# A change to a kernel

A Trainium2 kernel in raw Bass. Each change is traced through the code before it is run; then its result is given, and at the end why.

## The inputs

From the reference program:

~~~python
D_MODEL = 1024
BATCH = 1
SEQ = 1024
DEPTH = 1
GRID_W = 64
CTX_LEN = 256
D_MIX = D_MODEL
HG_WIDTH = D_MIX // 2
HG_HEAD_DIM = 128
HG_HEADS = HG_WIDTH // HG_HEAD_DIM
HG_EXPAND = 128
HG_KDIM = HG_HEADS * HG_EXPAND
POOL_WIDTH = D_MIX - HG_WIDTH
POOL_WINDOWS = (2, 4, 8, 16)
POOL_GROUP = POOL_WIDTH // len(POOL_WINDOWS)
IN_COLS = 2 * HG_KDIM + HG_KDIM + 2 * HG_WIDTH + POOL_WIDTH
CHUNK = 64
N_EXPERTS = 32
TOP_K = 4
D_FF = D_MODEL
SWIGLU_LIMIT = 7.0
SWIGLU_ALPHA = 1.702
MOE_BLOCK = 128
EPS = 1e-6
kernel_name = "hybrid_hgrn2_pool_moe_dit_block"
_drawn_inputs = setup_inputs
def setup_inputs(seed: int = 0) -> dict:
    key = jax.random.key(seed)
    ks = jax.random.split(key, 26)
    L, D, E, F = DEPTH, D_MODEL, N_EXPERTS, D_FF
    nrm = lambda k, s, sc: jax.random.normal(k, s, jnp.float32) * sc
    return {
        "x": nrm(ks[0], (BATCH, SEQ, D), 1.0),
        "c": nrm(ks[1], (BATCH, D), 1.0),
        "ctx": nrm(ks[2], (BATCH, CTX_LEN, D), 1.0),
        "c_ctx": nrm(ks[3], (D,), 1.0),
        "w_ada": nrm(ks[4], (L, D, 6 * D), 0.5 / math.sqrt(D)),
        "b_ada": nrm(ks[5], (L, 6 * D), 0.02),
        "g_pre_mix": 1.0 + nrm(ks[6], (L, D), 0.02),
        "g_post_mix": 1.0 + nrm(ks[7], (L, D), 0.02),
        "g_pre_ffn": 1.0 + nrm(ks[8], (L, D), 0.02),
        "g_post_ffn": 1.0 + nrm(ks[9], (L, D), 0.02),
        "w_in": nrm(ks[10], (L, D, IN_COLS), 1.0 / math.sqrt(D)),
        "w_out": nrm(ks[11], (L, D_MIX, D), 1.0 / math.sqrt(D_MIX)),
        "hgrn_lb_logits": nrm(ks[12], (L + 1, 2, HG_KDIM), 0.1),
        "hgrn_norm": 1.0 + nrm(ks[13], (L, HG_WIDTH), 0.02),
        "pool_w": nrm(ks[14], (L, len(POOL_WINDOWS), POOL_GROUP, POOL_GROUP), 1.0 / math.sqrt(POOL_GROUP)),
        "pool_scale": 1.0 + nrm(ks[15], (L, POOL_WIDTH), 0.1),
        "w_router": nrm(ks[16], (L, D, E), 1.0 / math.sqrt(D)),
        "b_router": nrm(ks[17], (L, E), 0.01),
        "w_gate": nrm(ks[18], (L, E, D, F), 1.0 / math.sqrt(D)),
        "b_gate": nrm(ks[19], (L, E, F), 0.01),
        "w_up": nrm(ks[20], (L, E, D, F), 1.0 / math.sqrt(D)),
        "b_up": nrm(ks[21], (L, E, F), 0.01),
        "w_down": nrm(ks[22], (L, E, F, D), 1.0 / math.sqrt(F)),
        "b_down": nrm(ks[23], (L, E, D), 0.01),
    }
def setup_inputs(seed=0):
    import zlib
    import numpy as np
    out = dict(_drawn_inputs(seed))
    spreads = {}
    factors = {'ctx': 6.955,
     'c_ctx': 8.0,
     'g_pre_mix': 3.838,
     'g_post_mix': 3.349,
     'g_post_ffn': 8.0,
     'hgrn_lb_logits': 8.0,
     'hgrn_norm': 5.713,
     'b_router': 3.001,
     'b_gate': 8.0,
     'b_up': 8.0,
     'b_down': 8.0}
    for name, (base, spread) in spreads.items():
        noise = np.random.default_rng([zlib.crc32(name.encode()), seed]).standard_normal(out[name].shape)
        drawn = base * np.exp(spread * noise) if base else spread * noise
        out[name] = __import__('jax').numpy.asarray(drawn.astype(out[name].dtype))
    for name, factor in factors.items():
        out[name] = (out[name] * factor).astype(out[name].dtype)
    return out
~~~

## The kernel

This version passes the check below. Parts that the changes do not touch are left out, as marked.

~~~python
from contextlib import ExitStack
import concourse.bass as bass
from concourse import mybir
ALU = mybir.AluOpType
ACT = mybir.ActivationFunctionType
AX_X = mybir.AxisListType.X
F32 = mybir.dt.float32
BF16 = mybir.dt.bfloat16
U32 = mybir.dt.uint32
I32 = mybir.dt.int32
P = 128
KIB = 1024
# ... lines 13 to 15 left out
TOP_K = 4
# ... lines 17 to 20 left out
BLOCK = 128
HALF_BLOCK = 64
FAR = 8192.0
def hybrid_block_kernel(nc, x, c, ctx_tok, c_ctx, w_ada, b_ada, g_pre_mix, g_post_mix, g_pre_ffn,
                        g_post_ffn, w_in, w_out, lb_logits, hgrn_norm, pool_w, pool_scale, w_router,
                        b_router, w_gate, b_gate, w_up, b_up, w_down, b_down, out):
    SEQ, D = x.shape[1], x.shape[2]
    CTX = ctx_tok.shape[1]
    KT = D // P
    TL, TC = SEQ // P, CTX // P
# ... lines 31 to 33 left out
    NE = w_router.shape[2]
    GRID_H = SEQ // GRID_W
    NG = len(WINDOWS)
    HALF = D // 2
# ... lines 38 to 42 left out
    with ExitStack() as st:
        def sem(name):
            return st.enter_context(nc.semaphore(name))
        def region(lo, hi):
            at = [16512 + int(lo * KIB)]
            def take(name, *shape, dt=F32, parts=P):
                n = 2 if dt == BF16 else 4
                for s in shape:
                    n *= s
                t = nc.alloc_sbuf_tensor_at(name, [parts, *shape], dt, offset=at[0])
                at[0] += (n + 31) // 32 * 32
                assert at[0] <= 16512 + hi * KIB, name
                return t
            return take
        ps = st.enter_context(nc.psum_tensor("ps", [P, 8, 512], F32))
        xn_dram = nc.dram_tensor("xn_rows", [SEQ, D], F32).ap()
        y_dram = nc.dram_tensor("y_rows", [SEQ + 2 * P, D], F32).ap()
# ... lines 60 to 63 left out
        box = [region(48, 56)("box0", 2048), region(132, 140)("box1", 2048)]
# ... lines 65 to 78 left out
        q_s, o_tok = r("q_sig", SEQ), r("o_tok", TL, P)
        r = region(108, 132)
# ... lines 81 to 83 left out
        q_raw = r("q_raw", SEQ)
        r = region(165, 191)
        states = [r("s_fwd", TL + 1, P), r("s_bwd", TL + 1, P)]
        k_mix = r("k_mix", SEQ)
        kT_sb = [k_mix[:, 0:512], k_mix[:, 512:1024]]
        att, v_tok, sig_g = r("att", TL, P), r("v_tok", NT, P), r("sig_g", TL, P)
        pw_sb = region(191, 193)("pw_sb", NG, P)
        wo_sb = region(0, 32)("w_out", KT, D)
        x1 = region(108, 140)("x1", TL, D)
        r = region(141, 165)
        hx2T = [r("hx2T0", KT, P), r("hx2T1", KT, P)]
# ... lines 95 to 105 stand in the diff
        cnt, many, end_e, is_it = r("cnt", NE), r("many", NE, TL), r("end_e", NE), r("is_it", NE)
        by_e, of_e = r("by_e", 3, NE), r("of_e", 3, NE)
        of_it, tab_it, first_it = r("of_it", 3), r("tab_it", 3), r("first_it", 2)
# ... lines 109 to 115 stand in the diff
        r = region(0, 64)
# ... lines 117 to 123 stand in the diff
        r = region(161, 181)
        gate_sb, up_sb, sig_sb, _, yrow = (r(n, D) for n in ("gate_sb", "up_sb", "sig_sb", "gap", "yrow"))
        r = region(189, 193)
        pos, rtab = r("pos", TL, NE), r("rtab", TL, NE)
        iota_b, cnt_t = r("iota_b", BLOCK), r("cnt_t", GRID_W)
        r = region(193, 206.84375)
        ident, ones, vecT = r("ident", P), r("ones", P), r("vecT", 120)
# ... lines 131 to 135 left out
        wr_sb, br_sb = r("wr_sb", KT, NE), r("br_sb", NE, parts=1)
        masks = r("masks", LEVELS, P)
        cnt_c, cnt_r = r("cnt_c", NG, GRID_W), r("cnt_r", NG, GRID_H)
        iota_e, upper_bf, ones_bf = r("iota_e", NE), r("upper_bf", P, dt=BF16), r("ones_bf", P, dt=BF16)
# ... lines 140 to 244 left out
        XPARTS = ((0, 4, 0), (4, 4, 0), (TL, TC, 1))
        XGROUPS = [(k, t0, nt, s) for t0, nt, s in XPARTS for k in range(KT)]
# ... lines 247 to 250 left out
        vec_in, x_in, misc_in = sem("vec_in"), [sem(f"x_in{k}") for k in range(3)], sem("misc_in")
        ring_in = [sem(f"ring_in{s}") for s in range(len(ring))]
        consts, passed = sem("consts"), sem("passed")
        pool_chain, dve_chain, act_chain = sem("pool_chain"), sem("dve_chain"), sem("act_chain")
        vec_psum, vec_sb, cond_sig, cond_ready, lb_ready = (
            sem(n) for n in ("vec_psum", "vec_sb", "cond_sig", "cond_ready", "lb_ready"))
        lb_diff = sem("lb_diff")
        ada_psum, mod_ready = sem("ada_psum"), sem("mod_ready")
        sq_done, var_ready, root_ready = sem("sq_done"), sem("var_ready"), sem("root_ready")
        xn_ready = sem("xn_ready")
        xt0_psum, xt0_act, xt0_dve = sem("xt0_psum"), sem("xt0_act"), sem("xt0_dve")
        hx_act, hx_dve = sem("hx_act"), sem("hx_dve")
        proj_psum, proj_evac = sem("proj_psum"), sem("proj_evac")
        qk_ready, mix_keys, lev_psum, lev_put = (sem(n) for n in ("qk_ready", "mix_keys", "lev_psum", "lev_put"))
        diag_psum, diag_put = sem("diag_psum"), sem("diag_put")
        kT_psum, kT_ready, u_psum, state_ready = sem("kT_psum"), sem("kT_ready"), sem("u_psum"), sem("state_ready")
        o_psum, o_ready = sem("o_psum"), sem("o_ready")
        box_used = sem("box_used")
        gated = sem("gated")
        wo_in, x1_in, brow_in = sem("wo_in"), sem("x1_in"), sem("brow_in")
        diag_ready, zeros_set = sem("diag_ready"), sem("zeros_set")
        yx_psum, yx_used, xn2_ready, xt2_psum, xt2_ready = (
            sem(n) for n in ("yx_psum", "yx_used", "xn2_ready", "xt2_psum", "xt2_ready"))
        xn2_out, y_in = [sem(f"xn2_out{k}") for k in range(2)], [sem(f"y_in{t}") for t in range(TL)]
        logit_psum, pieces = sem("logit_psum"), sem("pieces")
        top_diff, top_exp, mask_ready, cum_ready, pos_psum = (
            sem(n) for n in ("top_diff", "top_exp", "mask_ready", "cum_ready", "pos_psum"))
        diag_tab, tab_psum, tables, logit_read = (sem(n) for n in ("diag_tab", "tab_psum", "tables", "logit_read"))
        gu_in, dn_in = [[sem(f"{m}_in{k}") for k in range(KT)] for m in ("gu", "dn")]
        sel_ready, sel_psum, idx_ready, ids_ready = (
            sem(n) for n in ("sel_ready", "sel_psum", "idx_ready", "ids_ready"))
        xg_in, xT_psum, xT_ready = sem("xg_in"), sem("xT_psum"), sem("xT_ready")
# ... lines 283 to 293 stand in the diff
            return eng.value_load(int_e[0:1, bass.ds(m, 1)], min_val=0, max_val=NE - 1)
        def item_variant(eng, m):
            return eng.value_load(int_v[0:1, bass.ds(m, 1)], min_val=0, max_val=1)
        def last_item_of(eng, e):
            return eng.value_load(int_last[0:1, bass.ds(e, 1)], min_val=0, max_val=ITEMS - 1)
        def rows_of(w, e, k):
            return w[bass.ds(e, 1), :, k, :].rearrange("o p n -> p (o n)")
        def apart(eng):
            eng.sem_inc(passed, 1)
        def cols(w):
            return w[0].rearrange("(k p) n -> p k n", p=P)
        def chunk_is_used(eng, n):
            eng.wait_ge(proj_psum, chunks[n][1])
        block = st.enter_context(nc.Block())
        @block.sync
        def _(sp):
# ... lines 310 to 315 left out
            for k, (t0, nt, _) in enumerate(XPARTS):
                src = x[0] if t0 < TL else ctx_tok[0]
                lo = t0 % TL * P
                sp.dma_start(x_all[:, t0:t0 + nt, :], src[lo:lo + nt * P, :].rearrange("(t p) d -> p t d", p=P)
# ... lines 320 to 324 left out
            sp.dma_start(wr_sb[:], w_router[0].rearrange("(k p) e -> p k e", p=P)).then_inc(misc_in, 16)
            sp.dma_start(br_sb[:], b_router).then_inc(misc_in, 16)
            sp.wait_ge(consts, 3)
            sp.dma_start(pw_sb[:], pool_w[0].rearrange("g c d -> c g d")).then_inc(misc_in, 16)
            for n in range(KT + 2, len(chunks)):
                chunk_is_used(sp, n - 3)
                ring_load(n)
            sp.wait_ge(proj_psum, last_hx)
            for k in range(KT):
                sp.dma_start(wo_sb[:, k, :], w_out[0, k * P:(k + 1) * P, :]).then_inc(wo_in, 16)
            sp.wait_ge(qk_ready, 16 * (HEADS - 1) + 2)
            sp.wait_ge(diag_psum, 2 * HEADS)
            sp.wait_ge(box_used, NG)
# ... lines 338 to 344 stand in the diff
                sp.dma_start(wgt[2][:, k, :], W_DOWN[0, :, k, :]).then_inc(dn_in[k], 16)
            for t in range(TL):
# ... lines 347 to 352 stand in the diff
            sp.wait_ge(tables, 1)
            n_last = last_item(sp)
            with sp.Fori(0, NE - 1) as e:
                last = last_item_of(sp, e)
                for k in range(KT):
                    sp.wait_ge(gu_used, last * KT + (k + 1))
                    sp.dma_start(wgt[0][:, k, :], rows_of(W_GATE, e + 1, k)).then_inc(gu_in[k], 16)
                    sp.dma_start(wgt[1][:, k, :], rows_of(W_UP, e + 1, k)).then_inc(gu_in[k], 16)
            sp.wait_ge(y_added, n_last * 32 + 16 * (Y_ZERO + 2))
            for t in range(TL):
                sp.dma_start(y_all[:, t, :], y_dram[t * P:(t + 1) * P, :]).then_inc(y_in[t], 16)
            for t in range(TL):
                if t in FIN_POOL:
                    sp.wait_ge(fin_pool, FIN_POOL.index(t) + 1)
                else:
                    sp.wait_ge(fin_dve, sum(u not in FIN_POOL for u in range(t + 1)))
                sp.dma_start(out[0, t * P:(t + 1) * P, :], x1[:, t, :]).then_inc(out_done, 16)
            sp.wait_ge(out_done, 16 * TL)
        @block.gpsimd
        def _(pool):
            count = [0]
            def link(ins):
                count[0] += 1
                ins.then_inc(pool_chain, 1)
                pool.wait_ge(pool_chain, count[0])
            G = nc.gpsimd
            G.memset(box[0][:], 0.0).then_inc(zeros_set, 1)
# ... lines 380 to 422 left out
            for _ in range(P // NE - 1):
                link(G.tensor_scalar(part_t[:], part_e[:], float(NE), float(-NE), ALU.is_ge, ALU.mult))
# ... lines 425 to 429 left out
            G.iota(row_add[:, 0, 1:2], pattern=[[0, 1]], base=2 * (SEQ + P), channel_multiplier=2,
                   allow_small_or_imprecise_dtypes=True)
            link(G.iota(row_add[:, 0, 0:1], pattern=[[0, 1]], base=0, channel_multiplier=1,
                        allow_small_or_imprecise_dtypes=True))
            link(G.tensor_scalar(row_add[:, 0, 0:1], row_add[:, 0, 0:1], float(HALF_BLOCK), None, ALU.is_ge))
# ... lines 435 to 448 stand in the diff
            link(G.tensor_copy(bias_pc[NE:2 * NE], bias_rows[NE:2 * NE]))
            link(G.tensor_copy(bias_pc[2 * NE:3 * NE], bias_rows[2 * NE:3 * NE]))
            link(G.tensor_tensor(bias_rows[2 * NE:3 * NE], bias_rows[2 * NE:3 * NE], bias_pc[2 * NE:3 * NE],
                                 ALU.subtract))
            G.tensor_copy(bias_pc[2 * NE:3 * NE], bias_rows[2 * NE:3 * NE]).then_inc(pieces, 1)
            for k in range(2):
                pool.wait_ge(xn2_out[k], 16 * TL // 2)
# ... lines 456 to 464 left out
            def scatter(m):
                pool.wait_ge(y_added, m * 32 + 16 * Y_ZERO)
# ... lines 467 to 472 left out
                for h in range(2):
                    G.indirect_dma_start(y_halves, bass.IndirectOffsetOnAxis(ap=sidx_cur[:, h:h + 1], axis=0),
                                         yrow[:, h * HALF:(h + 1) * HALF], None, compute_op=ALU.add
# ... lines 476 to 481 stand in the diff
            scatter(n_last)
            pool.wait_ge(xg_in, n_last * 16 + 48)
            for t in FIN_POOL:
# ... lines 485 to 487 left out
        def _(act):
            A = nc.scalar
            count = [0]
            def link(ins):
                count[0] += 1
                ins.then_inc(act_chain, 1)
                act.wait_ge(act_chain, count[0])
            def root(n, lo, hi):
                act.wait_ge(var_ready, n + 1)
                A.activation(rs_s[:, lo:hi], rs_v[:, lo:hi], ACT.Sqrt).then_inc(root_ready, 1)
# ... lines 498 to 505 left out
            A.activation(sigc[:], vecT[:, V_C:V_C + 2 * KT], ACT.Sigmoid).then_inc(cond_sig, 1)
            act.wait_ge(lb_diff, 1)
            A.activation(lbT[:, 0, :], lbd[:], ACT.Sigmoid)
            A.activation(lbT[:, 1, :], lbd[:], ACT.Sigmoid, scale=-1.0).then_inc(lb_ready, 1)
            def evacuate(us):
                for ui in us:
# ... lines 512 to 514 left out
                    if kind == "a":
# ... lines 516 to 518 left out
                        A.copy(ada_rows[:, ai % 2, :], b[:, 0:QW]).then_inc(proj_evac, 1)
                    elif kind == "v":
# ... lines 521 to 523 left out
                        if t < TL:
                            A.copy(v_tok[:, t, :], b[:, 0:P])
                            A.activation(sig_g[:, t, :], b[:, P:2 * P], ACT.Sigmoid).then_inc(proj_evac, 1)
                        else:
                            A.copy(v_tok[:, t, :], b[:, 0:P]).then_inc(proj_evac, 1)
                    elif kind == "f":
                        h, d, part = a[:3]
# ... lines 531 to 536 left out
                    elif kind == "q":
                        h, _, part = a[:3]
# ... lines 539 to 541 left out
                        A.copy(q_raw[:, part * 512:part * 512 + 512], b).then_inc(proj_evac, 1)
                    elif kind == "u":
                        g, part = a[:2]
                        A.copy(mixT[:, HEADS + g, part * 512:part * 512 + 512], b).then_inc(proj_evac, 1)
# ... lines 546 to 555 left out
                    elif kind == "gain":
                        k, half = a[:2]
                        A.copy(gain[k][:, half * HALF:(half + 1) * HALF], b).then_inc(proj_evac, 1)
            def squares(k):
                t0, nt, _ = XPARTS[k]
# ... lines 561 to 567 left out
            def turned(part):
                for g in range(part * KT, (part + 1) * KT, 2):
                    k, t0, nt, _ = XGROUPS[g]
                    act.wait_ge(xt0_psum, g + 1)
                    A.copy(hxT[:, k, t0 * P:(t0 + nt) * P], ps[:, 3 + g % 4, 0:nt * P]).then_inc(xt0_act, 1)
# ... lines 573 to 583 left out
            for g in range(0, len(XGROUPS), 2):
                k, t0, nt, s = XGROUPS[g]
# ... lines 586 to 599 left out
            for h in range(HEADS):
# ... lines 601 to 608 left out
                for j, (d, lo, hi) in enumerate(BATCHES):
# ... lines 610 to 612 left out
                    A.copy(kT_sb[j % 2][:, 0:(hi - lo) * P], ps[:, 5, 0:(hi - lo) * P]).then_inc(kT_ready, 1)
# ... lines 614 to 624 left out
            def transposed_tile(t):
# ... lines 626 to 631 left out
                last.then_inc(xt2_ready, 1)
            def exponents(t):
                act.wait_ge(top_diff, t + 1)
                A.activation(w_route[:, t, :], w_route[:, t, :], ACT.Exp, accum_out=w_sum[:, t:t + 1]
                             ).then_inc(top_exp, 1)
            for t in range(TL):
                b = YX_BANK[t % 2]
                act.wait_ge(yx_psum, t + 1)
                A.activation(wide_t[:], ps[:, b:b + 2, :].rearrange("p a n -> p (a n)"), ACT.Square,
# ... lines 641 to 644 left out
                act.wait_ge(yx_used, t + 1)
                if t >= 2:
                    act.wait_ge(xn2_out[t % 2], 16 * (t // 2))
                    act.wait_ge(xt2_psum, t - 1)
                A.activation(xn_t[t % 2][:], x1[:, t, :], ACT.Square, accum_out=ssq[:, 0:1]).then_inc(sq_done, 1)
                root(ROOT_YX + 1 + 2 * t, 0, 1)
                if t >= 3:
                    exponents(t - 3)
                    A.activation(rs_s[:, 39:40], ones[:, 0:1], ACT.Sqrt)
# ... lines 654 to 659 stand in the diff
                    for k in range(4 * half, 4 * half + 4):
                        last = A.activation(xT[:, k, :], ps[:, 6 + half, (k % 4) * P:(k % 4 + 1) * P], ACT.Identity,
                                            bias=mod[:, 3 * KT + k, 0:1], scale=A2[:, k:k + 1])
                last.then_inc(xT_ready, 1)
            def sigmoid(m):
                act.wait_ge(gate_ready, m + 1)
                A.activation(sig_sb[:], gate_sb[:], ACT.Sigmoid, scale=SWIGLU_ALPHA).then_inc(sig_ready, 1)
            def weighted_rows(m):
                act.wait_ge(d_used, m * KT + KT)
                act.wait_ge(idx_ready, m + 1)
                act.wait_ge(y_added, m * 32 + 16 * Y_ZERO)
                apart(act)
                A.activation(yrow[:], ps[:, 4:6, :].rearrange("p a n -> p (a n)"), ACT.Copy,
                             scale=w_tab[:, bass.ds(m, 1)]).then_inc(yr_ready, 1)
            act.wait_ge(tables, 1)
# ... lines 675 to 680 stand in the diff
                sigmoid(i + 1)
                rows_transposed(i + 2)
                for k in range(KT):
                    act.wait_ge(d_used, i * KT + (k + 1))
                    act.dma_start(wgt[2][:, k, :], rows_of(W_DOWN, e, k)).then_inc(dn_in[k], 16)
                weighted_rows(i)
            weighted_rows(n_last)
            A.activation(rs_s[:, 0:1], rs_v[:, 0:1], ACT.Sqrt)
            for g, (lo, hi) in enumerate(FIN):
                for t in range(lo, hi):
                    act.wait_ge(y_in[t], 16)
                    A.activation(wide_t[:], y_all[:, t, :], ACT.Square, accum_out=ssq[:, t:t + 1]).then_inc(fin_sq, 1)
# ... lines 693 to 695 left out
        def _(dve):
            V = nc.vector
            count = [0]
            def link(ins):
                count[0] += 1
                ins.then_inc(dve_chain, 1)
                dve.wait_ge(dve_chain, count[0])
# ... lines 703 to 717 left out
            V.tensor_tensor(lbd[:], vecT[:, V_LB:V_LB + 2 * HEADS], vecT[:, V_LB + 2 * HEADS:V_LB + 4 * HEADS],
                            ALU.subtract).then_inc(lb_diff, 1)
# ... lines 720 to 724 left out
            def normed(k):
                t0, nt, _ = XPARTS[k]
# ... lines 727 to 731 left out
            def turned(part):
                for g in range(part * KT + 1, (part + 1) * KT, 2):
                    k, t0, nt, _ = XGROUPS[g]
                    dve.wait_ge(xt0_psum, g + 1)
                    V.tensor_copy(hxT[:, k, t0 * P:(t0 + nt) * P], ps[:, 3 + g % 4, 0:nt * P]).then_inc(xt0_dve, 1)
# ... lines 737 to 752 left out
            for g in range(1, len(XGROUPS), 2):
                k, t0, nt, s = XGROUPS[g]
# ... lines 755 to 777 left out
            def box_means(g):
                w = WINDOWS[g]
                dve.wait_ge(y_added, 16 * Y_ZERO)
# ... lines 781 to 818 left out
            for h in range(HEADS):
# ... lines 820 to 829 left out
                for d in range(2):
                    V.tensor_tensor(Qd[d], q_s[:], Fd[d][:, 0:SEQ], ALU.mult).then_inc(qk_ready, 1)
# ... lines 832 to 839 left out
                for lv in range(LEVELS):
# ... lines 841 to 853 left out
                    for part in range(2):
                        V.copy_predicated(att[:, 4 * part:4 * part + 4, :],
                                          masks[:, lv, :].bitcast(U32).unsqueeze(1).to_broadcast([P, 4, P]),
                                          ps[:, 3 + part, :].rearrange("p (c t) -> p c t", t=P)).then_inc(lev_put, 1)
# ... lines 858 to 889 left out
            def choose(t):
                dve.wait_ge(logit_psum, t + 1)
                V.tensor_copy(logit[:, t, :], ps[:, 7, t * NE:(t + 1) * NE]).then_inc(logit_read, 1)
# ... lines 893 to 895 left out
                link(V.tensor_copy(top_f[:, t, :], top_i[:, t, :]))
                link(V.tensor_scalar(mask[:, t, :], iota_e[:], top_f[:, t, 0:1], None, ALU.is_equal))
                for j in range(1, TOP_K):
                    link(V.scalar_tensor_tensor(out=mask[:, t, :], in0=iota_e[:], scalar=top_f[:, t, j:j + 1],
                                                in1=mask[:, t, :], op0=ALU.is_equal, op1=ALU.add))
# ... lines 901 to 907 left out
                V.tensor_scalar(w_route[:, t, :], top_v[:, t, 0:TOP_K], top_v[:, t, 0:1], None, ALU.subtract
                                ).then_inc(top_diff, 1)
            def weigh(t):
# ... lines 911 to 927 stand in the diff
                b = YX_BANK[t % 2]
                dve.wait_ge(sq_done, len(XPARTS) + 1 + 2 * t)
                rsqrt(ROOT_YX + 2 * t, 0, 1, D)
# ... lines 931 to 933 left out
                V.tensor_tensor(x1[:, t, :], x1[:, t, :], wide_t[:], ALU.add).then_inc(yx_used, 1)
                dve.wait_ge(sq_done, len(XPARTS) + 2 + 2 * t)
                rsqrt(ROOT_YX + 1 + 2 * t, 0, 1, D)
                if t >= 2:
                    dve.wait_ge(xn2_out[t % 2], 16 * (t // 2))
# ... lines 939 to 1018 left out
            def one_hot(out, m):
                return V.tensor_scalar(out[:], part_e[:].to_broadcast([P, P]), tab_e[:, bass.ds(m, 1)], None,
                                       ALU.is_equal)
            def swiglu(m, lk):
                dve.wait_ge(gu_used, m * KT + KT)
                one_hot(oh_gu, m + 1).then_inc(oh_ready, 1)
# ... lines 1025 to 1028 left out
                dve.wait_ge(gu_evac, m + 1)
                lk(V.scalar_tensor_tensor(out=up_sb[:], in0=up_sb[:], scalar=1.0, in1=gate_sb[:], op0=ALU.add,
                                          op1=ALU.mult))
                dve.wait_ge(sig_ready, m + 1)
# ... lines 1033 to 1039 stand in the diff
            build_sel(0, link)
            slots(0, link, first=True)
            build_sel(1, link)
# ... lines 1043 to 1048 stand in the diff
            build_sel(3, link)
            base = count[0]
            LOOP_LINKS = 5
            with dve.Fori(0, n_last) as i:
# ... lines 1053 to 1068 left out
            for g, (lo, hi) in enumerate(FIN):
                dve.wait_ge(fin_sq, hi)
                c_ = slice(lo, hi)
                V.tensor_scalar(rs_v[:, c_], ssq[:, c_], 1.0 / D, EPS, ALU.mult, ALU.add).then_inc(var_ready, 1)
# ... lines 1073 to 1086 left out
        def _(pe):
            T = nc.tensor
            pe.wait_ge(consts, 1)
            pe.wait_ge(vec_in, 160)
            T.transpose(ps[:, 7, 0:120], vec_rows[:], ident[0:120, 0:120]).then_inc(vec_psum, 1)
# ... lines 1092 to 1094 left out
            def ada_columns():
                if ada_open:
                    n, ai, ui = ada_open.pop()
                    pe.wait_ge(proj_evac, ui + 1)
                    for half in range(2):
                        nt = 2 * n + half
# ... lines 1101 to 1103 left out
            def run(us):
                for ui in us:
# ... lines 1106 to 1139 left out
                    else:
                        for k in range(KT):
# ... lines 1142 to 1146 left out
                            elif kind == "f":
                                h, d, part = a[:3]
                                lo, hi = ((0, 512), (512, SEQ), (SEQ, TOK))[part]
                                last = T.matmul(b[:, 0:hi - lo], w[:, k, d * P:(d + 1) * P], hxT[:, k, lo:hi], **go)
                            elif kind == "q":
                                part = a[2]
                                last = T.matmul(b, w[:, k, 0:P], hxT[:, k, part * 512:part * 512 + 512], **go)
                            else:
                                g, part = a[:2]
# ... lines 1156 to 1161 left out
            def turn(part):
                for g in range(part * KT, (part + 1) * KT):
                    k, t0, nt, _ = XGROUPS[g]
                    if k == 0:
                        pe.wait_ge(xn_ready, t0 + nt)
# ... lines 1167 to 1183 left out
            for h in range(HEADS):
# ... lines 1185 to 1194 left out
                for lv in range(LEVELS):
# ... lines 1196 to 1198 left out
                    for part in range(2):
                        if h or lv:
                            pe.wait_ge(lev_put, 2 * (h * LEVELS + lv - 1) + part + 1)
# ... lines 1202 to 1248 left out
            def turned_rows(t):
                pe.wait_ge(xn2_ready, t + 1)
                if t >= 1:
                    pe.wait_ge(xt2_ready, t)
                for k in range(KT):
                    last = T.transpose(ps[:, 5 + k // 4, (k % 4) * P:(k % 4 + 1) * P],
                                       xn_t[t % 2][:, k * P:(k + 1) * P], ident[:])
                last.then_inc(xt2_psum, 1)
            def logits(t):
                pe.wait_ge(xt2_ready, t + 1)
                if t >= 1:
                    pe.wait_ge(logit_read, t)
                lg = ps[:, 7, t * NE:(t + 1) * NE]
                for k in range(KT):
                    T.matmul(lg, hx2T[t % 2][:, k, :], wr_sb[:, k, :], start=k == 0, stop=False)
                T.matmul(lg, ones[0:1, :], br_sb[:], start=False, stop=True).then_inc(logit_psum, 1)
            def places(t):
                pe.wait_ge(mask_ready, t + 1)
                last = T.matmul(ps[:, 0, t * NE:(t + 1) * NE], upper_bf[:], mask_bf[:, t, :], start=True, stop=t == 0)
                if t:
                    pe.wait_ge(cum_ready, t)
# ... lines 1270 to 1275 stand in the diff
                if t == 0:
                    pe.wait_ge(proj_evac, window[HEADS])
                    yx(t, K_EARLY)
                    run(range(window[HEADS + 1], len(units)))
                    pe.wait_ge(proj_evac, len(units))
                    yx(t, K_LATE).then_inc(yx_psum, 1)
                elif t < TL:
                    if t >= 2:
                        pe.wait_ge(yx_used, t - 1)
                    yx(t, K_EARLY + K_LATE).then_inc(yx_psum, 1)
                if 1 <= t < TL:
# ... lines 1287 to 1292 stand in the diff
                    turned_rows(t - 1)
# ... lines 1294 to 1299 stand in the diff
            def slot_sums(m):
                pe.wait_ge(sel_ready, m + 1)
                if not (isinstance(m, int) and m < 2):
                    pe.wait_ge(gu_evac, m - 1)
                apart(pe)
                for t in range(TL):
                    last = T.matmul(ps[:, 3, 0:RW], sel[:, t, :], rtab_bf[:, t, :], start=t == 0, stop=t == TL - 1)
                last.then_inc(sel_psum, 1)
            def rows(m):
# ... lines 1309 to 1312 left out
                for k in range(KT):
                    last = T.transpose(ps[:, 6 + k // 4, (k % 4) * P:(k % 4 + 1) * P], xg[:, k * P:(k + 1) * P],
                                       ident[:])
# ... lines 1316 to 1342 left out
            def small_gate_up(m, e):
                N = HALF_BLOCK
# ... lines 1345 to 1350 left out
                for k in range(KT):
                    pe.wait_ge(gu_in[k], e * 32 + 32)
                    for w in range(2):
                        for j in range(2):
                            last = T.matmul(ps[N * j:N * j + N, 2 * w, :], xT[:, k, 0:N],
                                            wgt[w][:, k, j * 512:j * 512 + 512], start=False, stop=k == KT - 1)
                    last.then_inc(gu_used, 1)
            def hidden(m):
# ... lines 1359 to 1361 left out
                for k in range(KT):
                    last = T.transpose(ps[:, 6 + k // 4, (k % 4) * P:(k % 4 + 1) * P], h_sb[:, k * P:(k + 1) * P],
                                       ident[:])
                last.then_inc(hT_psum, 1)
            def down(m):
# ... lines 1367 to 1370 left out
                v = item_variant(pe, m)
                with pe.If(v == 1):
                    whole_down(m)
# ... lines 1374 to 1398 stand in the diff
            pe.wait_ge(pieces, 1)
# ... lines 1400 to 1406 stand in the diff
            hidden(0)
            with pe.Fori(0, n_last) as i:
                gate_up(i + 1)
# ... lines 1410 to 1414 left out
_INS = ["x", "c", "ctx", "c_ctx", "w_ada", "b_ada", "g_pre_mix", "g_post_mix", "g_pre_ffn", "g_post_ffn", "w_in",
        "w_out", "hgrn_lb_logits", "hgrn_norm", "pool_w", "pool_scale", "w_router", "b_router", "w_gate", "b_gate",
        "w_up", "b_up", "w_down", "b_down"]
# ... lines 1418 to 1434 left out
~~~

## The check

Each version is built for the chip and then run in the instruction-level simulator with its race detector on. The run must end, and the outputs must be finite and agree with the reference within bounds. A version can fail by a data race, a semaphore race, a deadlock, NaN or inf, wrong values, a read of memory that it has not written, or a refusal by the build. The simulator fills memory that was never written with NaN and refuses most reads of bytes that still belong to an earlier tile.

## Change 1, to the kernel above

~~~diff
--- before.py
+++ after.py
@@ -95,11 +95,17 @@
         xn_t = [r("xn0", D), r("xn1", D)]
         gain = [None, r("gain_ffn", D)]
         gain[0] = r("gain_mix", D)
-        bias_rows = region(165, 177)("bias_rows", 3, D)
-        bias_pc = region(181, 187)("bias_pc", 3, D, dt=BF16)
+        bias_rows = region(165, 173)("bias_rows", 2, D)
+        bias_pc = region(181, 185)("bias_pc", 2, D, dt=BF16)
         rtab_bf = region(187, 189)("rtab_bf", TL, RW, dt=BF16)
         wide_t = region(177, 181)("wide_t", D)
-        r = region(64, 72)
+        b_dn = [region(69, 71)("b_dn0", HALF, parts=NE), region(185, 187)("b_dn1", HALF, parts=NE)]
+        wT = region(161, 165)("wT", TL, P, parts=NE)
+        r = region(149, 157)
+        y0_sb = [r(f"y0_{b}", HALF) for b in range(4)]
+        r = region(177, 181)
+        y0_sb += [r(f"y0_{b}", HALF) for b in range(4, 6)]
+        r = region(64, 69)
         tab_e, tab_b = r("tab_e", NTAB), r("tab_b", NTAB)
         int_e, int_v = r("int_e", NTAB, dt=I32), r("int_v", NTAB, dt=I32)
         int_last, int_n = r("int_last", NE, dt=I32), r("int_n", 8, dt=I32)
@@ -109,7 +115,7 @@
         tab_diag = r("tab_diag", 3, NTAB)
         r = region(165, 177)
         logit, mask = r("logit", TL, NE), r("mask", TL, NE)
-        oh_j, wtmp = r("oh_j", TL, NE), r("wtmp", TL, NE)
+        oh_j, w_full = r("oh_j", TL, NE), r("w_full", TL, NE)
         mask_bf, cum_bf = r("mask_bf", TL, NE, dt=BF16), r("cum_bf", TL, NE, dt=BF16)
         w_route, top_v, top_f = r("w_route", TL, TOP_K), r("top_v", TL, 8), r("top_f", TL, 8)
         top_i, w_sum = r("top_i", TL, 8, dt=U32), r("w_sum", TL)
@@ -117,7 +123,7 @@
         wgt = [r(n, KT, D) for n in ("w_gate_e", "w_up_e")] + [region(72, 104)("w_down_e", KT, D)]
         y_all = region(0, 32)("y_all", TL, D)
         r = region(104, 108)
-        sel, oh_gu, oh_d = r("sel", TL, BLOCK, dt=BF16), r("oh_gu", P, dt=BF16), r("oh_d", P, dt=BF16)
+        sel, oh_gu = r("sel", TL, BLOCK, dt=BF16), r("oh_gu", P, dt=BF16)
         w_tab, sidx_tab = r("w_tab", NTAB), r("sidx_tab", NTAB, 2, dt=U32)
         r = region(141, 157)
         xg, xT, h_sb, hT = r("xg", D), r("xT", KT, BLOCK), r("h_sb", D), r("hT", KT, BLOCK)
@@ -283,11 +289,17 @@
         oh_ready, gu_used, gate_ready, gu_evac, sig_ready, h_ready = (
             sem(n) for n in ("oh_ready", "gu_used", "gate_ready", "gu_evac", "sig_ready", "h_ready"))
         hT_psum, hT_ready, d_used, yr_ready = sem("hT_psum"), sem("hT_ready"), sem("d_used"), sem("yr_ready")
+        w_full_ready, wT_psum, wT_ready, y0_psum, y0_ready = (
+            sem(n) for n in ("w_full_ready", "wT_psum", "wT_ready", "y0_psum", "y0_ready"))
+        b_dn_in, y0_out = sem("b_dn_in"), [sem(f"y0_out{b}") for b in range(len(y0_sb))]
         sidx_copied, y_added = sem("sidx_copied"), sem("y_added")
         fin_sq, fin_scaled, fin_dve, fin_pool, out_done = (
             sem(n) for n in ("fin_sq", "fin_scaled", "fin_dve", "fin_pool", "out_done"))
-        Y_ZERO = SEQ // P + 2
+        Y_ZERO = 2
         W_GATE, W_UP, W_DOWN = (w[0].rearrange("e (k p) n -> e p k n", p=P) for w in (w_gate, w_up, w_down))
+        def rows_begun(eng, bs):
+            for b in bs:
+                eng.wait_ge(y0_out[b], 16 * len(range(b, 2 * TL, len(y0_sb))))
         def last_item(eng):
             return eng.value_load(int_n[0:1, 0:1], min_val=NE - 1, max_val=ITEMS - 1)
         def item_expert(eng, m):
@@ -338,7 +350,7 @@
             sp.dma_start(x1[:], x[0].rearrange("(t p) d -> p t d", p=P)).then_inc(x1_in, 16)
             sp.wait_ge(o_psum, 2 * HEADS)
             for part in range(3):
-                for m, b in enumerate((b_gate, b_up, b_down)):
+                for m, b in enumerate((b_gate, b_up)):
                     sp.dma_start(bias_rows[part * NE:(part + 1) * NE, m, :], b[0]).then_inc(brow_in, 16)
             sp.wait_ge(gated, 2 * HEADS)
             for k in range(KT):
@@ -347,6 +359,8 @@
                 sp.wait_ge(xn2_ready, t + 1)
                 sp.dma_start(xn_dram[t * P:(t + 1) * P, :], xn_t[t % 2][:]).then_inc(xn2_out[t % 2], 16)
             sp.wait_ge(yx_psum, TL)
+            for h in range(2):
+                sp.dma_start(b_dn[h][:], b_down[0][:, h * HALF:(h + 1) * HALF]).then_inc(b_dn_in, 16)
             for k in range(KT):
                 sp.dma_start(wgt[0][:, k, :], W_GATE[0, :, k, :]).then_inc(gu_in[k], 16)
                 sp.dma_start(wgt[1][:, k, :], W_UP[0, :, k, :]).then_inc(gu_in[k], 16)
@@ -435,14 +449,14 @@
             pool.sem_inc(consts, 1)
             pool.wait_ge(zeros_set, 1)
             for b in range(Y_ZERO):
-                pool.dma_start(y_dram[b * P:(b + 1) * P, :], box[0][:, 0:D]).then_inc(y_added, 16)
+                pool.dma_start(y_dram[SEQ + b * P:SEQ + (b + 1) * P, :], box[0][:, 0:D]).then_inc(y_added, 16)
             pool.wait_ge(o_ready, 2 * HEADS)
             G.iota(slot_ids[:, 0, :], pattern=[[0, 2], [1, HALF_BLOCK]], base=0, channel_multiplier=0,
                    allow_small_or_imprecise_dtypes=True)
             G.iota(slot_ids[:, 1, :], pattern=[[1, BLOCK]], base=0, channel_multiplier=0,
                    allow_small_or_imprecise_dtypes=True).then_inc(ids_ready, 1)
             R3 = slice(0, 3 * NE)
-            pool.wait_ge(brow_in, 16 * 9)
+            pool.wait_ge(brow_in, 16 * 6)
             link(G.memset(bias_pc[:], 0.0))
             link(G.tensor_copy(bias_pc[R3], bias_rows[R3]))
             link(G.tensor_tensor(bias_rows[R3], bias_rows[R3], bias_pc[R3], ALU.subtract))
@@ -476,6 +490,7 @@
                                          ).then_inc(y_added, 16)
             for m in range(3):
                 gather(m)
+            rows_begun(pool, range(len(y0_sb)))
             with pool.Fori(0, n_last) as i:
                 gather(i + 3)
                 scatter(i)
@@ -654,6 +669,31 @@
             transposed_tile(TL - 1)
             for t in range(TL - 3, TL):
                 exponents(t)
+            def weights_turned(t0, nt):
+                act.wait_ge(wT_psum, t0 + nt)
+                A.copy(wT[:, t0:t0 + nt, :], ps[0:NE, 5 + t0 // 4, t0 % 4 * P:(t0 % 4 + nt) * P].rearrange(
+                    "p (t s) -> p t s", s=P)).then_inc(wT_ready, nt)
+            def first_rows(t):
+                for h in range(2):
+                    n = 2 * t + h
+                    b = n % len(y0_sb)
+                    act.wait_ge(y0_psum, n + 1)
+                    if n >= len(y0_sb):
+                        act.wait_ge(y0_out[b], 16 * (n // len(y0_sb)))
+                    A.copy(y0_sb[b][:], ps[:, 2 + 2 * h, :]).then_inc(y0_ready, 1)
+                    act.wait_ge(y0_ready, n + 1)
+                    act.dma_start(y_dram[t * P:(t + 1) * P, h * HALF:(h + 1) * HALF], y0_sb[b][:]
+                                  ).then_inc(y0_out[b], 16)
+            for k in range(2):
+                act.wait_ge(xn2_out[k], 16 * TL // 2)
+            weights_turned(0, 4)
+            for t in range(4):
+                first_rows(t)
+            weights_turned(4, 3)
+            for t in range(4, TL - 1):
+                first_rows(t)
+            weights_turned(TL - 1, 1)
+            first_rows(TL - 1)
             def rows_transposed(m):
                 for half in range(2):
                     act.wait_ge(xT_psum, m * 2 + (half + 1))
@@ -675,6 +715,7 @@
             n_last = last_item(act)
             rows_transposed(0)
             sigmoid(0)
+            rows_begun(act, range(4, 6))
             rows_transposed(1)
             with act.Fori(0, n_last) as i:
                 e = item_expert(act, i + 1)
@@ -911,17 +952,23 @@
                 dve.wait_ge(top_exp, t + 1)
                 link(V.reciprocal(w_sum[:, t:t + 1], w_sum[:, t:t + 1]))
                 link(V.tensor_scalar(w_route[:, t, :], w_route[:, t, :], w_sum[:, t:t + 1], None, ALU.mult))
-                link(V.tensor_scalar(rtab[:, t, :], iota_e[:], top_f[:, t, 0:1], w_route[:, t, 0:1], ALU.is_equal,
+                link(V.tensor_scalar(w_full[:, t, :], iota_e[:], top_f[:, t, 0:1], w_route[:, t, 0:1], ALU.is_equal,
                                      ALU.mult))
                 for j in range(1, TOP_K):
                     link(V.tensor_scalar(oh_j[:, t, :], iota_e[:], top_f[:, t, j:j + 1], w_route[:, t, j:j + 1],
                                          ALU.is_equal, ALU.mult))
-                    link(V.tensor_tensor(rtab[:, t, :], rtab[:, t, :], oh_j[:, t, :], ALU.add))
+                    last = V.tensor_tensor(w_full[:, t, :], w_full[:, t, :], oh_j[:, t, :], ALU.add)
+                    if j < TOP_K - 1:
+                        link(last)
+                last.then_inc(w_full_ready, 1)
+                dve.wait_ge(w_full_ready, t + 1)
+                rest = w_full
                 for piece in range(3):
                     part = rtab_bf[:, t, 3 + piece * NE:3 + (piece + 1) * NE]
-                    link(V.tensor_copy(part, rtab[:, t, :]))
+                    link(V.tensor_copy(part, rest[:, t, :]))
                     if piece < 2:
-                        link(V.tensor_tensor(rtab[:, t, :], rtab[:, t, :], part, ALU.subtract))
+                        link(V.tensor_tensor(rtab[:, t, :], rest[:, t, :], part, ALU.subtract))
+                        rest = rtab
             dve.wait_ge(pieces, 1)
             link(V.tensor_copy(rtab_bf[:, :, 0:3], slot_const[:]))
             for t in range(TL):
@@ -1033,7 +1080,6 @@
                 V.tensor_tensor(h_sb[:], up_sb[:], sig_sb[:], ALU.mult).then_inc(h_ready, 1)
             def hidden_transposed(m):
                 dve.wait_ge(hT_psum, m + 1)
-                one_hot(oh_d, m)
                 V.tensor_copy(hT[:].rearrange("p k s -> p (k s)"), ps[:, 6:8, :].rearrange("p a n -> p (a n)")
                               ).then_inc(hT_ready, 1)
             dve.wait_ge(ids_ready, 1)
@@ -1043,6 +1089,7 @@
             slots(1, link)
             build_sel(2, link)
             one_hot(oh_gu, 0).then_inc(oh_ready, 1)
+            rows_begun(dve, range(4))
             swiglu(0, link)
             slots(2, link)
             hidden_transposed(0)
@@ -1270,6 +1317,20 @@
                     last = T.matmul(ps[:, 0, t * NE:(t + 1) * NE], ones_bf[:], cum_bf[:, t - 1, :], start=False,
                                     stop=True)
                 last.then_inc(pos_psum, 1)
+            def weights_turned(t0, nt):
+                pe.wait_ge(xt2_ready, TL)
+                for t in range(t0, t0 + nt):
+                    pe.wait_ge(w_full_ready, t + 1)
+                    last = T.transpose(ps[0:NE, 5 + t // 4, t % 4 * P:(t % 4 + 1) * P], w_full[:, t, :], ident[:])
+                last.then_inc(wT_psum, nt)
+            def first_rows(t):
+                pe.wait_ge(wT_ready, t + 1)
+                pe.wait_ge(b_dn_in, 32)
+                pe.wait_ge(yx_used, TL)
+                for h in range(2):
+                    if t:
+                        pe.wait_ge(y0_ready, 2 * t + h - 1)
+                    T.matmul(ps[:, 2 + 2 * h, :], wT[:, t, :], b_dn[h][:], start=True, stop=True).then_inc(y0_psum, 1)
             K_EARLY, K_LATE = [*range(KT - 1, HEADS - 1, -1), *range(HEADS - 1)], [HEADS - 1]
             pe.wait_ge(wo_in, 16 * KT)
             for t in range(TL + 3):
@@ -1287,6 +1348,10 @@
                     turned_rows(t - 1)
                 if 2 <= t < TL + 2:
                     logits(t - 2)
+                if t == TL + 2:
+                    weights_turned(0, 4)
+                    for early in range(2):
+                        first_rows(early)
                 if t >= 3:
                     places(t - 3)
                 if t == TL:
@@ -1294,6 +1359,11 @@
             pe.wait_ge(cum_ready, TL)
             T.matmul(ps[:, 0, TL * NE:(TL + 1) * NE], ones_bf[:], cum_bf[:, TL - 1, :], start=True, stop=True
                      ).then_inc(pos_psum, 1)
+            for t in range(2, 4):
+                first_rows(t)
+            weights_turned(4, TL - 5)
+            for t in range(4, TL - 1):
+                first_rows(t)
             pe.wait_ge(diag_tab, 1)
             T.matmul(ps[:, 1, 0:3 * NTAB], ones[:], tab_diag[:].rearrange("p a n -> p (a n)"), start=True, stop=True
                      ).then_inc(tab_psum, 1)
@@ -1374,25 +1444,20 @@
                 with pe.If(v == 0):
                     small_down(m)
             def whole_down(m):
-                for b in range(2):
-                    T.matmul(ps[:, 4 + b, :], oh_d[:], bias_pc[:, 2, b * 512:b * 512 + 512], start=True, stop=False)
                 for k in range(KT):
                     pe.wait_ge(dn_in[k], m * 16 + 16)
                     for b in range(2):
                         last = T.matmul(ps[:, 4 + b, :], hT[:, k, :], wgt[2][:, k, b * 512:b * 512 + 512],
-                                        start=False, stop=k == KT - 1)
+                                        start=k == 0, stop=k == KT - 1)
                     last.then_inc(d_used, 1)
             def small_down(m):
                 N = HALF_BLOCK
-                for j in range(2):
-                    T.matmul(ps[N * j:N * j + N, 4, :], oh_d[:, 0:N], bias_pc[:, 2, j * 512:j * 512 + 512], start=True,
-                             stop=False)
                 for k in range(KT):
                     pe.wait_ge(dn_in[k], m * 16 + 16)
                     half, kk = divmod(k, KT // 2)
                     for j in range(2):
                         last = T.matmul(ps[N * j:N * j + N, 4, :], hT[:, kk, N * half:N * half + N],
-                                        wgt[2][:, k, j * 512:j * 512 + 512], start=False, stop=k == KT - 1)
+                                        wgt[2][:, k, j * 512:j * 512 + 512], start=k == 0, stop=k == KT - 1)
                     last.then_inc(d_used, 1)
             pe.wait_ge(tables, 1)
             n_last = last_item(pe)
@@ -1400,7 +1465,10 @@
             slot_sums(0)
             pe.wait_ge(idx_ready, 1)
             slot_sums(1)
+            weights_turned(TL - 1, 1)
+            first_rows(TL - 1)
             rows(0)
+            pe.wait_ge(y0_ready, 2 * TL)
             gate_up(0)
             rows(1)
             slot_sums(2)
~~~

### Trace

1. The diff in order.
   - bias_rows/bias_pc lose row 2. New: b_dn (69-71, 185-187 KiB), wT (161-165), y0_sb (149-157, 177-181). Tables shrink to 64-69.
   - wtmp becomes w_full; oh_d goes.
   - New semaphores w_full_ready, wT_psum, wT_ready, y0_psum, y0_ready, b_dn_in and y0_out[6]. Y_ZERO goes 10 to 2. rows_begun is added.
   - SP: six bias-row DMAs and two b_dn loads.
   - Pool: zeroes only rows SEQ and up, brow_in 96, rows_begun before scatters.
   - ACT: weights_turned, first_rows, rows_begun for buffers 4 and 5.
   - DVE: weigh uses w_full; oh_d one-hot removed; rows_begun for 0..3.
   - PE: transposes in banks 5/6, matmuls in banks 2/4, a y0_ready wait, and bias matmuls removed from both downs.

2. Table space, limit 5120 bytes. Fixed: int_last 128, int_n 32, cnt 128, many 1024, end_e 128, is_it 128, by_e 384, of_e 384, three padded smalls 96: 2432. Seven rows of NTAB fp32 are left 2688 bytes, so NTAB up to 96 fits. NTAB is not printed. 4096 assignments in blocks of 128 over 32 experts give at most 63 items, and 66 entries would take 7 x 288 = 2016, total 4448. Nothing printed suggests an overflow. bias_rows is exactly 8192, bias_pc 4096, each b_dn 2048, wT 4096, four y0 buffers 8192, two more 4096: exact fits.

3. Does wT overwrite a live gain? hx2T takes 141-149, xn0/xn1 149-157, gain_ffn 157-161, gain_mix 161-165. The mix gain belongs to the x1 update, which ends in `.then_inc(yx_used, 1)`. ACT has waited yx_used 8 in its t=7 trip. wT then lies under gate_sb, taken up in step 8.

4. y0_sb 0..3 lie on xn_t. ACT waits both xn2_out to 64, four DMAs each, so the stores have read them. PE's reads ended before xt2_psum 8, met in transposed_tile(7). Buffers 4 and 5 lie on wide_t, where DVE might still work after yx_used. xt2_psum 8 follows xn2_ready 8, which follows DVE's row work. That closes it.

5. b_dn loads: SP has passed xn2_ready 8 and yx_psum 8. At 185-187 stood v_tok: states 165-174, k_mix to 178, att to 182, v_tok 182-187, and o_psum was waited. bias_pc now ends at 185. The earlier tenant of 69-71 is in left-out lines; projection and mixing are finished by yx_psum 8. First reader: PE waits b_dn_in 32, the full count of both DMAs.

6. w_full at 168-169 overlaps old bias_rows. DVE waits pieces before the routing loop, after Pool's last read of those rows. The first one-hot writes all 32 columns of tile t; j=1,2 add with link and j=3 increments w_full_ready, on which DVE itself waits before the pieces are split. rtab is first written at piece 0's subtraction and read only afterwards, through rest. LOOP_LINKS is untouched: the removed one_hot(oh_d) had no link.

7. Transposes: in [128,32], out ps[0:32, bank, 128], a legal PE shape. Bank 5 takes t=0..3. PE waits xt2_ready 8, so ACT's earlier reads of banks 5 and 6 are over. Bank 6 takes t=4..6, and later t=7. Could the t=7 write meet ACT's copy of 4..6? first_rows(4) waits wT_ready 5, reachable only as 4+3=7 after that copy. No collision. ACT's waits are 4, 7, 8 against PE sums 4, 7, 8. The increments of 3 and 4 on compute instructions differ from the usual 1: the Trainium skill's overview says compute semaphores go by 1, which is a risk for a builder check, though no printed line shows such a refusal.

8. Rows: n=2t+h, banks 2 and 4. PE at t=0 waits yx_used 8; t=1,h=0 waits y0_ready 1, the copy of n=0; t=4,h=1 waits 8, the copy of n=7; t=7,h=1 waits 14, the copy of n=13. Each is the earlier use of the same bank. ACT waits y0_psum n+1, then for n=6 y0_out[0] 16, for n=12 y0_out[0] 32, for n=15 y0_out[3] 32. It waits its own y0_ready before issuing the DMA. One DMA is in flight per y0_out, so the Trainium skill's DMA warning about shared semaphores is met. rows_begun asks 48 for b=0..3 and 32 for b=4,5, the true totals. DVE waits b=0..3, which includes n=15; through ACT and PE that covers every wT and w_full read before gate_sb and up_sb are filled, and the DMA reads before h_sb and hT. yrow waits for 4 and 5 on ACT. slot_sums uses bank 3 and tab uses bank 1; `pe.wait_ge(y0_ready, 2 * TL)` precedes gate_up(0), freeing banks 2 and 4.

9. DRAM order. Zero DMAs cover rows 1024..1279 and the token rows come from y0_out. Scatters add only after rows_begun on Pool for all six. box_means waits 32, exactly both zero DMAs. The final y_added count is n_last*32+64, two zeros and n_last+1 pairs. Token rows get every byte: 8 tiles by two halves.

10. Deadlock? PE's t=10 trip needs w_full_ready 4 before places(7). Logits(7) was issued in trip 9, so choose(7) and ACT exponents(7) can run. ACT then serves first_rows(0..3). weights_turned(4,3) stands before tab_psum and needs weigh(4..6); DVE's order there is left out. t=7 is split off until after slot_sums(1), whose matmuls need rtab_bf of every tile, hence weigh(7). No cycle appears in printed lines. rows(0) follows, and ACT reaches rows_transposed(0) only after its own first_rows(7), for which PE has already issued the matmuls.

11. Values. The base is the sum over experts of w_e times b_down_e, with K=32 in fp32. Each item adds w times h·W_down, so the bias is counted once. Whole down starts banks 4 and 5 at k=0. Small down starts at k=0 for j=0 on partitions 0-63 and j=1 on 64-127; the Trainium skill's PSUM page makes the clear per bank and written quadrants, so j=1 leaves j=0's bits alone. Padding slots have zero weight and land in zeroed rows, harmlessly.

12. Forecast: a pass. The riskiest access is the scatter-add onto rows written from the ACT queue, closed by `rows_begun(pool, range(len(y0_sb)))`. What remains is DVE's unseen order of weigh against the tables, and the increments above 1.

Verdict before the run: it passes the check (chance of passing: 80 in 100).

### Result

The version passed the check. It also gave the right result on a Trainium2 chip.

## Why change 1 passed

A near version failed with a data race:

~~~text
RaceCondition: Single-core race (core 0)
WRITE(h_sb_144) without proper synchronization with prior op READ(y0_0_101) that updates y0_out0 to 48, but this WRITE only waited on y0_out0 >= 32. The prior op is SDMA packets on HWDGE queue of Activation (qActDynamicHW) engines 0,1,2,3,4,5,6,7,8,9,10,11,12,13,14,15 (#22 on engine 0).
Prior Instruction I-1718 : ACT DMACopy wait:S[y0_ready]>=13 out=[dt.float32@y_rows_set+786432:[[1024, 128], [1, 512]]] in=[dt.float32@y0_0_101_set:[[512, 128], [1, 512]]] queue=qActDynamicHW mode=Copy oob_is_err=True cce_op=AluOpType.bypass single_packet=False ant_dge_precooked=True  update:S[y0_out0]+=16
[cut]
~~~

From that version to this one:

~~~diff
--- before.py
+++ after.py
@@ -298,4 +298,7 @@
         Y_ZERO = 2
         W_GATE, W_UP, W_DOWN = (w[0].rearrange("e (k p) n -> e p k n", p=P) for w in (w_gate, w_up, w_down))
+        def rows_begun(eng, bs):
+            for b in bs:
+                eng.wait_ge(y0_out[b], 16 * len(range(b, 2 * TL, len(y0_sb))))
         def last_item(eng):
             return eng.value_load(int_n[0:1, 0:1], min_val=NE - 1, max_val=ITEMS - 1)
@@ -488,6 +491,5 @@
             for m in range(3):
                 gather(m)
-            for b in range(len(y0_sb)):
-                pool.wait_ge(y0_out[b], 16 * len(range(b, 2 * TL, len(y0_sb))))
+            rows_begun(pool, range(len(y0_sb)))
             with pool.Fori(0, n_last) as i:
                 gather(i + 3)
@@ -714,4 +716,5 @@
             rows_transposed(0)
             sigmoid(0)
+            rows_begun(act, range(4, 6))
             rows_transposed(1)
             with act.Fori(0, n_last) as i:
@@ -1087,4 +1090,5 @@
             build_sel(2, link)
             one_hot(oh_gu, 0).then_inc(oh_ready, 1)
+            rows_begun(dve, range(4))
             swiglu(0, link)
             slots(2, link)
~~~

The sharpest risk is the new buffers' address. `region(149, 157)` puts `y0_sb[0]` to `y0_sb[3]` on `h_sb` (149-153) and `hT` (153-157), and `region(177, 181)` puts buffers 4 and 5 on `yrow`.

The near version's message names the first overlap. The DMA writing at element 786432 = 768·1024 is t=6, h=0, so n=12, the third use of buffer 0, bringing `y0_out0` to 48. The write to `h_sb` had only 32 behind it. That equals ACT's own reuse wait, `16 * (n // len(y0_sb))` at n=12, likely inherited through later semaphores. Waiting for ACT's copy, or for its next instruction, does not show that the DMA has read the buffer.

Here `rows_begun(dve, range(4))` stands before `swiglu(0, link)`, so DVE waits for 48 on buffers 0 to 3 before the first write of `h_sb`, and of `hT` after it. `rows_begun(act, range(4, 6))` asks for 32 on buffers 4 and 5 before `yrow` is written; no run shows it missing alone.

The deciding rule, from the Trainium skill's DMA page and the message, is that the DMA's full completion count shows it finished, and the lower count of an earlier reuse wait does not.

The trace in hindsight. Step 8 decided it: it recounted 48 for buffers 0 to 3 and 32 for 4 and 5, and tied the DVE wait to `h_sb` and `hT`, exactly the near version's fault. Step 12 named another access, the scatter-add, as riskiest; its wait stands too.

One figure in step 2 is false, without effect: `tab_diag` is a single tensor of 3 x NTAB, padded once, so 66 entries take 4 x 288 + 800 = 1952 bytes and 4384 in total, not 2016 and 4448. The counts 2432, 2688, 64 and 14 recompute.

Left-out lines carried part of step 2 (NTAB), step 4 (`transposed_tile` and DVE's row work), step 5 (earlier tenant of 69-71) and step 10 (DVE's order of `weigh`). The pass settles for the build and simulator that the tables fit, that no cycle exists and that increments of 3 and 4 are accepted; the chip run gave the right result with them.

To carry over. When a change adds DMA source buffers over memory that other engines later write, check that each first writer waits for the last use's full count on that buffer's DMA semaphore, not the lower count of an earlier reuse wait.
